# A change to a kernel

A Trainium2 kernel in raw Bass. Each change is traced through the code before it is run; then its result is given, and at the end why.

## The inputs

From the reference program:

~~~python
D_MODEL = 1024
BATCH = 1
SEQ = 2048
DEPTH = 1
DEC_BATCH = 8
DEC_SEQ = 4
PAST_LEN = 2048
PAGE_SIZE = 128
HEAD_DIM = 64
N_ATTN_HEADS = 8
ATTN_WIDTH = N_ATTN_HEADS * HEAD_DIM
CONV_WIDTH = D_MODEL - ATTN_WIDTH
CONV_KERNEL = 31
CONV_HIST = CONV_KERNEL - 1
IN_WIDTH = 3 * ATTN_WIDTH + 2 * CONV_WIDTH
DILATED_PATTERNS = ((128, 1), (512, 4), (2048, 16))
WINDOW_MAX = max(w for w, _ in DILATED_PATTERNS)
NUM_BUCKETS = 32
MAX_DISTANCE = WINDOW_MAX
D_FF = 4 * D_MODEL
N_MOD = 6
EPS = 1e-6
kernel_name = "hybrid_dilated_attn_conformer_conv_step"
_drawn_inputs = setup_inputs
def setup_inputs(seed: int = 0) -> dict:
    key = jax.random.key(seed)
    ks = jax.random.split(key, 24)
    f32 = jnp.float32
    winc = min(WINDOW_MAX, PAST_LEN)
    nrm = lambda k, shape, s: s * jax.random.normal(k, shape, f32)
    return {
        "x_prompt": nrm(ks[0], (BATCH, SEQ, D_MODEL), 1.0),
        "x_sample": nrm(ks[1], (DEC_BATCH, DEC_SEQ, D_MODEL), 1.0),
        "cache_k": nrm(ks[2], (DEPTH, DEC_BATCH, winc, N_ATTN_HEADS, HEAD_DIM), 1.0),
        "cache_v": nrm(ks[3], (DEPTH, DEC_BATCH, winc, N_ATTN_HEADS, HEAD_DIM), 1.0),
        "state_conv": nrm(ks[4], (DEPTH, DEC_BATCH, CONV_HIST, CONV_WIDTH), 0.5),
        "c_prompt": nrm(ks[5], (BATCH, D_MODEL), 1.0),
        "c_sample": nrm(ks[6], (DEC_BATCH, D_MODEL), 1.0),
        "rel_bias": nrm(ks[7], (NUM_BUCKETS, N_ATTN_HEADS), 0.5),
        "norm1_g": 1.0 + nrm(ks[8], (DEPTH, D_MODEL), 0.02),
        "norm2_g": 1.0 + nrm(ks[9], (DEPTH, D_MODEL), 0.02),
        "w_ada": nrm(ks[10], (DEPTH, D_MODEL, N_MOD * D_MODEL), 0.5 * D_MODEL ** -0.5),
        "b_ada": nrm(ks[11], (DEPTH, N_MOD * D_MODEL), 0.02),
        "w_in": nrm(ks[12], (DEPTH, D_MODEL, IN_WIDTH), D_MODEL ** -0.5),
        "q_norm_g": 1.0 + nrm(ks[13], (DEPTH, HEAD_DIM), 0.02),
        "k_norm_g": 1.0 + nrm(ks[14], (DEPTH, HEAD_DIM), 0.02),
        "conv_dw": nrm(ks[15], (DEPTH, CONV_KERNEL, CONV_WIDTH), CONV_KERNEL ** -0.5),
        "conv_dw_b": nrm(ks[16], (DEPTH, CONV_WIDTH), 0.02),
        "conv_ln_g": 1.0 + nrm(ks[17], (DEPTH, CONV_WIDTH), 0.02),
        "conv_ln_b": nrm(ks[18], (DEPTH, CONV_WIDTH), 0.02),
        "w_pw2": nrm(ks[19], (DEPTH, CONV_WIDTH, CONV_WIDTH), CONV_WIDTH ** -0.5),
        "w_o": nrm(ks[20], (DEPTH, D_MODEL, D_MODEL), D_MODEL ** -0.5),
        "w_ff1": nrm(ks[21], (DEPTH, D_MODEL, D_FF), D_MODEL ** -0.5),
        "w_ff2": nrm(ks[22], (DEPTH, D_FF, D_MODEL), D_FF ** -0.5),
    }
def setup_inputs(seed=0):
    import zlib
    import numpy as np
    out = dict(_drawn_inputs(seed))
    spreads = {}
    factors = {'rel_bias': 4.233,
     'norm1_g': 2.864,
     'norm2_g': 6.217,
     'q_norm_g': 30.769,
     'k_norm_g': 8.587,
     'conv_dw_b': 8.0,
     'conv_ln_g': 27.521,
     'conv_ln_b': 70.684}
    for name, (base, spread) in spreads.items():
        noise = np.random.default_rng([zlib.crc32(name.encode()), seed]).standard_normal(out[name].shape)
        drawn = base * np.exp(spread * noise) if base else spread * noise
        out[name] = jnp.asarray(drawn.astype(out[name].dtype))
    for name, factor in factors.items():
        out[name] = (out[name] * factor).astype(out[name].dtype)
    return out
~~~

## The kernel

This version passes the check below. Parts that the changes do not touch are left out, as marked.

~~~python
from contextlib import ExitStack
import numpy as np
import concourse.bass as bass
from concourse import mybir
F32 = mybir.dt.float32
F32R = mybir.dt.float32r
U32 = mybir.dt.uint32
I32 = mybir.dt.int32
ALU = mybir.AluOpType
ACT = mybir.ActivationFunctionType
AX = mybir.AxisListType
P = 128
# ... lines 13 to 15 left out
NT = SEQ // P
# ... lines 17 to 19 left out
H, DH = 8, 64
AW = H * DH
# ... lines 22 to 32 left out
EPS = 1e-6
# ... lines 34 to 40 left out
def rows_of(i):
    return P if i < NT else NS
# ... lines 43 to 79 left out
def build(nc, I, O):
# ... lines 81 to 98 left out
    with whole:
# ... lines 100 to 107 left out
        def keep(name, shape, dt=F32):
            return whole.enter_context(nc.sbuf_tensor(name, shape, dt))
# ... lines 110 to 148 left out
        def rsqrt(v, step, y, a, t):
            step(v.tensor_scalar(t.bitcast(U32), a.bitcast(U32), 1, None, ALU.logical_shift_right))
            step(v.tensor_scalar(y.bitcast(I32), t.bitcast(I32), -1.0, float(MAGIC), ALU.mult, ALU.add))
            for _ in range(3):
                step(v.scalar_tensor_tensor(out=t, in0=y, scalar=-0.5, in1=y, op0=ALU.mult, op1=ALU.mult))
                step(v.tensor_tensor(t, t, a, ALU.mult))
                step(v.scalar_tensor_tensor(out=y, in0=t, scalar=1.5, in1=y, op0=ALU.add, op1=ALU.mult))
# ... lines 156 to 165 left out
        with conv:
# ... lines 167 to 170 left out
            def cv(name, shape, dt=F32):
                return conv.enter_context(nc.sbuf_tensor(name, shape, dt))
# ... lines 173 to 191 left out
            def ff_load_up(sp, f, slot, half):
                src = I["w_ff1"][0, :, f * P:(f + 1) * P].rearrange("(k p) c -> p k c", p=P)
                sp.dma_start(ff_raw[:, slot, half * D:(half + 1) * D].rearrange("p (k c) -> p k c", k=KT), src).then_inc(ff_w_ld[slot], 16)
# ... lines 195 to 203 left out
            def load_qk_w(sp, k):
                sp.dma_start(w_ring4[:, k % 4], I["w_in"][0, k * P:(k + 1) * P, 0:2 * AW]).then_inc(qk_w_ld[k % 4], 16)
# ... lines 206 to 213 left out
            def fr(name, shape, dt=F32):
                return front.enter_context(nc.sbuf_tensor("vu_" + name, shape, dt))
# ... lines 216 to 225 left out
            ssq = fr("ssq", [P, NT + 1])
            rs_a = fr("rs_a", [P, 2])
            rs_t = fr("rs_t", [P, 2])
            z_ps = [front.enter_context(nc.psum_tensor(f"vu_z_ps{i}", [P, 512], F32)) for i in range(4)]
# ... lines 230 to 236 left out
            with ExitStack() as st:
                def sb(name, shape, dt=F32):
                    return st.enter_context(nc.sbuf_tensor(name, shape, dt))
                def ps(name, shape, dt=F32):
                    return st.enter_context(nc.psum_tensor(name, shape, dt))
# ... lines 242 to 286 left out
                rs_done, gain_done = sem("rs_done"), sem("gain_done")
# ... lines 288 to 292 left out
                with nc.Block() as block:
# ... lines 294 to 337 left out
                    def _(act):
# ... lines 339 to 365 left out
                        def square(i):
                            act.wait_ge(x_ld[i], 16)
                            if i == 0:
                                act.wait_ge(cT_pe, 1)
                                act.wait_ge(v0, 1)
                            else:
                                act.wait_ge(sq_done, 1)
                            act.activation(x_sq, x_in[:, i], ACT.Square, accum_out=ssq[:, i:i + 1]).then_inc(sq_done, 1)
                        def norm_x(i):
                            act.wait_ge(rs_done, 1)
# ... lines 376 to 413 left out
                    def _(pe):
# ... lines 415 to 419 left out
                        def partial(n):
# ... lines 421 to 423 left out
                            for half in range(2):
                                for j in range(4):
                                    k = 4 * half + j
                                    mm = pe.matmul(mod_ps[n % 2][32 * j:32 * j + 32, :], cT[:, k], w_ring[n % NW][:, k], start=half == 0, stop=half == 1)
# ... lines 428 to 442 left out
                        def table(g):
# ... lines 444 to 447 left out
                            if g < 3:
                                pe.matmul(tb_ps[g % 2][0:H, 0:RW], rel33[:], hotP[:, g * RW:(g + 1) * RW], start=True, stop=True).then_inc(tb_pe, 1)
# ... lines 450 to 484 left out
                    def _(v):
                        step = Chain(v, v0)
                        step(v.memset(ssq[:], 1.0))
                        step(v.memset(cT[:], 0.0))
                        v.wait_ge(sig_done, 1)
                        v.tensor_tensor(c_sb, c_sb, sig_c, ALU.mult).then_inc(silu_done, 1)
# ... lines 491 to 498 left out
                        for t in range(DS):
                            ins = v.tensor_scalar(pairE[:, :, :, t], relS[:].unsqueeze(1).to_broadcast([P, 4, H]), ownT[:, t:t + 1], None, ALU.mult)
                        step(ins)
                        v.sem_inc(rel_ready, 1)
# ... lines 503 to 505 left out
                        v.sem_inc(vec_done, 1)
                        def table(g):
                            v.wait_ge(tb_pe, g + 1)
                            if g < 3:
                                v.tensor_copy(biasB[:, g * RW:(g + 1) * RW], tb_ps[g % 2][0:H, 0:RW]).then_inc(tb_done, 1)
# ... lines 511 to 516 left out
                        def shifted(n):
# ... lines 518 to 520 left out
                            v.sem_inc(sel_d, 1)
# ... lines 522 to 535 left out
                        step(v.scalar_tensor_tensor(out=gain1[:], in0=modT[:, M_SC1:M_SC1 + 8, :], scalar=1.0,
                                                    in1=vecT[:, V_N1:V_N1 + 8].unsqueeze(2).to_broadcast([P, KT, 9]),
                                                    op0=ALU.add, op1=ALU.mult))
                        v.sem_inc(gain_done, 1)
                        v.wait_ge(sq_done, 2)
                        step(v.tensor_scalar(rs_a[:], ssq[:, 0:2], 1.0 / D, EPS, ALU.mult, ALU.add))
                        rsqrt(v, step, rstd1[:, 0:2], rs_a[:], rs_t[:])
                        v.sem_inc(rs_done, 1)
# ... lines 544 to 556 left out
            with ExitStack() as st:
                def sb(name, shape, dt=F32):
                    return st.enter_context(nc.sbuf_tensor("vu_" + name, shape, dt))
                def ps(name, shape, dt=F32):
                    return st.enter_context(nc.psum_tensor("vu_" + name, shape, dt))
# ... lines 562 to 566 left out
                v_sb = sb("v_sb", [P, 2, AW])
# ... lines 568 to 578 left out
                sq_done, rs_done = sm("sq_done"), sm("rs_done")
# ... lines 580 to 582 left out
                z_pe, hv = sm("z_pe"), sm("hv")
# ... lines 584 to 588 left out
                with nc.Block() as block:
                    @block.sync
                    def _(sp):
                        def load_x(i):
# ... lines 593 to 595 left out
                            sp.dma_start(x_in[0:rows_of(i), i % 2], src).then_inc(x_ld[i % 2], 16)
                        def load_q(d):
                            if d >= 4:
                                sp.wait_ge(q_pe, d - 3)
                            q, half = divmod(d, 2)
                            src = I["w_ada"][0, half * 4 * P:(half + 1) * 4 * P, 2 * D + q * QC:2 * D + (q + 1) * QC]
                            sp.dma_start(q_slot(d), src.rearrange("(k p) n -> p k n", p=P)).then_inc(q_ld[d % 4], 16)
                        def store_h(i):
# ... lines 604 to 606 left out
                            n = rows_of(i)
# ... lines 608 to 655 left out
                    def _(pool):
                        for i in (2, 5, 8):
                            pool.wait_ge(z_pe, NC * i)
                            copy_cache(pool, i // 3)
                        for h in range(H):
                            if h % 2 == 0:
                                pool.wait_ge(z_pe, NC * (9 + h // 2))
                            pool.dma_start(bias_d[h], brow_d[h:h + 1].to_broadcast([P, 3 * RW])).then_inc(rep_out, 16)
                        pool.wait_ge(rep_out, 16 * H)
                    @block.scalar
                    def _(act):
                        def square(i):
                            n = rows_of(i)
                            act.wait_ge(x_ld[i % 2], 16 * (i // 2))
                            act.activation(x_nrm[0:n], x_in[0:n, i % 2], ACT.Square, accum_out=ssq[0:n, i:i + 1]).then_inc(sq_done, 1)
                        def squares(i):
                            act.wait_ge(xt_pe, i)
                            act.wait_ge(x_nrmd, i)
                            square(i)
                            if i + 1 <= NT:
                                act.wait_ge(sq_done, i - 1)
                                square(i + 1)
                        def norm_x(i):
                            n = rows_of(i)
                            if i >= 2:
                                act.wait_ge(rs_done, i // 2)
# ... lines 682 to 693 left out
                        def split_hi(i):
                            n = rows_of(i)
                            act.wait_ge(h_done, i + 1)
                            if i >= 2:
                                act.wait_ge(z_pe, NC * (i - 1))
                                act.wait_ge(hs_out[i % 2], 32 * (i // 2))
                            act.activation(h_hi[:, i % 2, :, 0:n], h_full[:, :, 0:n], ACT.Copy).then_inc(hi_done, 1)
                        def outputs(i):
                            n = rows_of(i)
                            if i >= 2:
                                act.wait_ge(v_out[i % 2], 16 * (i // 2))
                            act.wait_ge(z_pe, 3 * i + 1)
                            act.activation(v_sb[0:n, i % 2], z_ps[(3 * i) % 4][0:n], ACT.Copy).then_inc(v_done, 1)
                            act.wait_ge(z_pe, 3 * i + 3)
                            if i >= 2:
                                act.wait_ge(glu_done, i - 1)
                            act.activation(gate[0:n, i % 2], z_ps[(3 * i + 2) % 4][0:n], ACT.Sigmoid).then_inc(gate_done, 1)
                        act.sem_inc(x_nrmd, 2)
                        act.sem_inc(h_done, 2)
                        act.sem_inc(hi_done, 2)
                        for i in range(2):
                            act.sem_inc(x_ld[i], 16)
# ... lines 716 to 733 left out
                    def _(v):
                        step = Chain(v, hv)
                        def split_lo(i):
                            n = rows_of(i)
# ... lines 738 to 740 left out
                        def modulate_sample():
                            v.wait_ge(xt_pe, NT + 1)
                            for k in range(KT):
                                view = h_full[:, k, 0:NS].rearrange("p (b t) -> p b t", t=DS)
                                step(v.tensor_tensor(view, xt_ps[:, k, 0:NS].rearrange("p (b t) -> p b t", t=DS),
                                                     gain1[:, k, 0:DB].unsqueeze(2).to_broadcast([P, DB, DS]), ALU.mult))
                                ins = v.tensor_tensor(view, view, modT[:, M_SH1 + k, 0:DB].unsqueeze(2).to_broadcast([P, DB, DS]), ALU.add)
                            ins.then_inc(h_done, 1)
                        def early(ops):
                            for s, j in ops:
# ... lines 751 to 756 left out
                                if j == TAPS - 1:
                                    step.need(step.last)
                                    v.sem_inc(dw_done, 1)
# ... lines 760 to 769 left out
                        def inverse(i):
                            m = min(2, NT + 1 - i)
                            v.wait_ge(sq_done, i + m - 2)
                            step(v.tensor_scalar(rstd1[:, i:i + m], ssq[:, i:i + m], 1.0 / D, EPS, ALU.mult, ALU.add))
                            step(v.tensor_copy(rs_a[:, 0:m], rstd1[:, i:i + m]))
                            rsqrt(v, step, rstd1[:, i:i + m], rs_a[:, 0:m], rs_t[:, 0:m])
                            v.sem_inc(rs_done, 1)
# ... lines 777 to 782 left out
                        v.sem_inc(lo_done, 2)
                        v.memset(gluT[:, :, 0:HIST], 0.0)
                        inverse(2)
                        for i in range(NT + 1):
                            n = rows_of(i)
# ... lines 788 to 793 left out
                            v.tensor_tensor(glu[0:n, i % 2], z_ps[(3 * i + 1) % 4][0:n], gate[0:n, i % 2], ALU.mult).then_inc(glu_done, 1)
# ... lines 795 to 818 left out
                        step(v.scalar_tensor_tensor(out=gain2[:], in0=modT[:, M_SC2:M_SC2 + 8, :], scalar=1.0,
                                                    in1=vecT[:, V_N2:V_N2 + 8].unsqueeze(2).to_broadcast([P, KT, 9]),
                                                    op0=ALU.add, op1=ALU.mult))
                    @block.tensor
                    def _(pe):
                        def turn_x(i):
                            n = rows_of(i)
# ... lines 826 to 831 left out
                        def products(i, columns):
                            n = rows_of(i)
                            pe.wait_ge(lo_done, i + 1)
                            for c in columns:
                                g = NC * i + c
                                if g >= 4:
                                    pe.wait_ge(glu_done, (g - 4) // 3 + 1)
                                z = z_ps[g % 4][0:n, :]
                                for k in range(KT):
                                    hi, lo = h_hi[:, i % 2, k, 0:n], h_lo[:, i % 2, k, 0:n]
                                    cols = slice(c * 512, (c + 1) * 512)
                                    pe.matmul(z, hi, w_hi[:, k, cols], start=k == 0, stop=False)
                                    pe.matmul(z, hi, w_lo[:, k, cols], start=False, stop=False)
                                    mm = pe.matmul(z, lo, w_hi[:, k, cols], start=False, stop=k == KT - 1)
                                mm.then_inc(z_pe, 1)
                        def turn_glu(i):
                            n = rows_of(i)
# ... lines 849 to 854 left out
                        def partial(q):
                            if q >= 1:
                                pe.wait_ge(sel_d, q)
                            for half in range(2):
                                d = 2 * q + half
                                pe.wait_ge(q_ld[d % 4], 16 * (d // 4 + 1))
                                for j in range(4):
                                    mm = pe.matmul(q_ps[32 * j:32 * j + 32, 0:QC], cT[:, 4 * half + j], q_slot(d)[:, j], start=half == 0, stop=half == 1)
# ... lines 863 to 881 left out
                        pe.sem_inc(xt_pe, 2)
                        pe.sem_inc(z_pe, NC)
                        products(1, (0,))
                        turn_hist(0)
                        partial(0)
                        products(1, (1,))
# ... lines 888 to 890 left out
                        products(1, (2,))
# ... lines 892 to 894 left out
                        for i in range(2, NT + 1):
# ... lines 896 to 899 left out
                            products(i, range(NC))
# ... lines 901 to 907 left out
            def right(name, shape):
                return first.enter_context(nc.sbuf_tensor(name, shape, F32, side="right"))
# ... lines 910 to 933 left out
            with ExitStack() as st:
                def sb(name, shape, dt=F32):
                    return st.enter_context(nc.sbuf_tensor("qk_" + name, shape, dt))
                def ps(name, shape, dt=F32):
                    return st.enter_context(nc.psum_tensor("qk_" + name, shape, dt))
# ... lines 939 to 941 left out
                w_hi = sb("w_hi", [P, KT, 2 * AW], F32R)
                w_lo = sb("w_lo", [P, KT, 2 * AW], F32R)
# ... lines 944 to 947 left out
                tile_at = [NT, NT - 1] + list(range(NT - 1))
                sqr = sb("sqr", [P, 2 * AW])
                nrm = sb("nrm", [P, 2, 2 * AW])
                kgain = sb("kgain", [P, DH])
                qgain = sb("qgain", [P, 1])
                ssq = sb("ssq", [P, 2 * H])
                rsq = sb("rsq", [P, 2, 2 * H])
                tmp = sb("tmp", [P, 2 * H])
# ... lines 956 to 958 left out
                z_ps = [ps(f"z_ps{i}", [P, 512]) for i in range(6)]
# ... lines 960 to 962 left out
                w_hid, w_lod, z_pe, hv, cv_d = sm("w_hi_done"), sm("w_lo_done"), sm("z_pe"), sm("hv"), sm("cv_done")
                sqr_done, red_done, z_free, nrm_done, t_pe, t_done = (
                    sm("sqr_done"), sm("red_done"), sm("z_free"), sm("nrm_done"), sm("t_pe"), sm("t_done"))
                k_out, t_out = [stored["k_out0"], stored["k_out1"]], [sm("t_out0"), sm("t_out1")]
                dw_done, dw_out, rs_done = sm("dw_done"), sm("dw_out"), sm("rs_done")
# ... lines 968 to 972 left out
                with nc.Block() as block:
                    @block.sync
                    def _(sp):
                        def load_h(u):
                            if u >= HB:
                                sp.wait_ge(z_pe, 2 * (u - HB + 1))
                            for part, tile in ((0, h_hi), (1, h_lo)):
                                sp.dma_start(tile[u % HB].bitcast(F32), hs_d[tile_at[u], part]).then_inc(h_ld[u % HB], 16)
                        def store_k(u):
                            sp.wait_ge(nrm_done, u + 1)
                            i = tile_at[u]
                            if i < NT:
                                sp.dma_start(O["new_k_prompt"][0, 0, i * P:(i + 1) * P].rearrange("t h d -> t (h d)"),
                                             nrm[:, u % 2, AW:]).then_inc(k_out[u % 2], 16)
                            else:
                                for b in range(DB):
                                    sp.dma_start(O["new_k_sample"][0, b, WINC - DS:WINC].rearrange("t h d -> t (h d)"),
                                                 nrm[DS * b:DS * b + DS, u % 2, AW:]).then_inc(k_out[u % 2], 16)
                        def store_t(u):
                            i = tile_at[u]
                            n = rows_of(i)
                            sp.wait_ge(t_done, u + 1)
                            c0 = int(i < NT)
                            sp.dma_start(qt_d[:, c0:4, i * P:i * P + n], qkT[:, u % 2, 0, c0:4, 0:n]).then_inc(t_out[u % 2], 16)
                            sp.dma_start(kt_d[:, c0:4, i * P:i * P + n], qkT[:, u % 2, 1, c0:4, 0:n]).then_inc(t_out[u % 2], 16)
                        load_h(2)
                        for k in range(4, KT):
                            sp.wait_ge(w_lod, k - 3)
                            load_qk_w(sp, k)
                        for half in range(2):
                            sp.dma_start(qgain[half * DH:(half + 1) * DH, :], I["q_norm_g"][0].rearrange("(d o) -> d o", o=1)).then_inc(gain_in, 16)
                        sp.dma_start(kgain[:], I["k_norm_g"].to_broadcast([P, DH])).then_inc(gain_in, 16)
                        for u in range(NT + 1):
                            if u + HB <= NT:
                                load_h(u + HB)
                            if u == 6:
                                for h in range(2):
                                    sp.dma_start(first_b[:, h:h + 1], bias_rows(h, 0, 1)).then_inc(first_in, 16)
                                for p in range(3):
                                    for src, dst in by_block(value_rows(0), p, first_v[:, p]):
                                        sp.dma_start(dst, src).then_inc(first_in, 16)
                            if u >= 1:
                                store_k(u - 1)
                            if u >= 3:
                                store_t(u - 3)
                        sp.wait_ge(dw_done, 1)
                        sp.dma_start(dw_d[:, :, SEQ:TOK], dwS[:]).then_inc(dw_out, 16)
                        store_k(NT)
                        for u in range(NT - 2, NT + 1):
                            store_t(u)
                        sp.wait_ge(dw_out, 16)
                        sp.wait_ge(k_out[0], 16 * (8 + DB))
                        sp.wait_ge(k_out[1], 16 * 8)
                        sp.wait_ge(t_out[0], t_stored(NT + 2))
                        sp.wait_ge(t_out[1], t_stored(NT + 1))
                        sp.wait_ge(first_in, 16 * 8)
                    @block.gpsimd
                    def _(pool):
                        for i in (2, 5, 8):
                            pool.wait_ge(z_pe, 2 * i)
# ... lines 1033 to 1039 stand in the diff
                            if u == 0:
                                act.wait_ge(gain_set, 1)
                            act.wait_ge(t_pe, 2 * u + 1)
                            i = tile_at[u]
                            c0 = int(i < NT)
# ... lines 1045 to 1069 stand in the diff
                        for k in range(KT):
                            act.wait_ge(qk_w_ld[k % 4], 16 * (k // 4 + 1))
# ... lines 1072 to 1083 stand in the diff
                        def head_norms(u):
                            n = rows_of(tile_at[u])
                            v.wait_ge(sqr_done, u + 1)
                            ins = v.tensor_reduce(ssq[0:n], sqr[0:n].rearrange("p (h d) -> p h d", d=DH), AX.X, ALU.add)
                            ins.then_inc(red_done, 1)
                            v.wait_ge(red_done, u + 1)
                            step(v.tensor_scalar(ssq[0:n], ssq[0:n], 1.0 / DH, EPS, ALU.mult, ALU.add))
                            if u >= 2:
# ... lines 1092 to 1100 stand in the diff
                            v.wait_ge(w_hid, k + 1)
                            v.tensor_tensor(w_lo[:, k], w_ring4[:, k % 4], w_hi[:, k].bitcast(F32), ALU.subtract).then_inc(w_lod, 1)
                        v.wait_ge(gain_in, 16 * 3)
                        v.tensor_scalar(qgain[:], qgain[:], -float(DH) ** -0.5, None, ALU.mult).then_inc(gain_set, 1)
                        view = lambda t: t[:].rearrange("p c (b t) -> p c b t", t=DS)
                        for j in range(TAPS):
                            w = tapT[:, j * CC:(j + 1) * CC].unsqueeze(2).unsqueeze(3).to_broadcast([P, CC, DB, DS])
                            if j == 0:
                                step(v.tensor_tensor(view(dwS), gluS[:, :, :, j:j + DS], w, ALU.mult))
                                step(v.tensor_tensor(dwS[:], dwS[:], vecT[:, V_CB:V_CB + CC].unsqueeze(2).to_broadcast([P, CC, NS]), ALU.add))
                            else:
                                step(v.tensor_tensor(view(dwT), gluS[:, :, :, j:j + DS], w, ALU.mult))
# ... lines 1113 to 1130 stand in the diff
                                for k in range(KT):
                                    if u == 0 and c == 0:
                                        pe.wait_ge(w_lod, k + 1)
                                    hi, lo = h_hi[u % HB][:, k, 0:n], h_lo[u % HB][:, k, 0:n]
                                    cols = slice(c * 512, (c + 1) * 512)
                                    pe.matmul(z, hi, w_hi[:, k, cols], start=k == 0, stop=False)
                                    pe.matmul(z, hi, w_lo[:, k, cols], start=False, stop=False)
                                    mm = pe.matmul(z, lo, w_hi[:, k, cols], start=False, stop=k == KT - 1)
# ... lines 1139 to 1155 stand in the diff
            both.close()
            with ExitStack() as st:
                def sb(name, shape, dt=F32):
                    return st.enter_context(nc.sbuf_tensor("pa_" + name, shape, dt))
                def ps(name, shape, dt=F32):
                    return st.enter_context(nc.psum_tensor("pa_" + name, shape, dt))
                def sm(name):
                    return sem("pa_" + name)
                PAIRS = H // 2
                bias = sb("bias", [P, H - 2, 3, 2 * NB])
                first_b2 = sb("first_b2", [P, 2, 2, 2 * NB])
                qT = [first_q, sb("qT", [P, SEQ])]
                kT = [first_k, sb("kT", [P, SEQ])]
                vp = [first_v, sb("vp", [P, 3, NT, P])]
                def bias_of(h, p):
                    if h < 2:
                        return first_b2[:, h, p - 1] if p else first_b[:, h]
                    return bias[:, h - 2, p]
# ... lines 1174 to 1181 left out
                stat = sb("stat", [P, 3, NT, 2, H])
# ... lines 1183 to 1198 left out
                def turned(eng, u):
                    if by_act(u):
                        eng.wait_ge(ta_done, (u + 1) // 4)
                    else:
                        eng.wait_ge(tv_done, u + 1 - (u + 1) // 4)
                def tokens(p, t, prev):
# ... lines 1205 to 1207 left out
                    return slice(first, first + (count - 1) * d + 1, d)
# ... lines 1209 to 1213 left out
                with nc.Block() as block:
# ... lines 1215 to 1253 left out
                    def _(pool):
                        step = Chain(pool, cv_d)
                        def late_pair(i):
                            j, c = divmod(i, CC)
                            step(pool.tensor_scalar(tap_x[:], gluT[:, c, j + SEQ - LATE:j + SEQ], tap(j, c), None, ALU.mult))
# ... lines 1259 to 1263 left out
                        pool.sem_inc(dw_done, 1)
                    @block.tensor
                    def _(pe):
                        def scores(u):
# ... lines 1268 to 1271 left out
                            for hh in range(2):
                                if u >= 2:
                                    pe.wait_ge(s_done, 2 * (u - 2) + hh + 1)
                                part = slice(hh * DH, hh * DH + DH)
                                pe.matmul(s_ps(u, hh)[:, 0:(1 + prev) * NB], qT[b][part, tokens(p, t, 0)], kT[b][part, tokens(p, t, prev)],
                                          start=True, stop=True).then_inc(s_pe, 1)
                        def turn(u):
                            prev = has_prev(*units[u][1:3])
                            pe.wait_ge(e_done, 2 * u + 2)
                            if u >= 2:
                                turned(pe, u - 2)
# ... lines 1283 to 1286 left out
                        def weigh(u):
# ... lines 1288 to 1291 left out
                            turned(pe, u)
                            if u >= 1:
                                pe.wait_ge(oT_done, u)
                            for j in range(1 + prev):
                                for hh in range(2):
                                    part = slice(hh * DH, hh * DH + DH)
# ... lines 1298 to 1314 left out
                    def copy_turned(eng, u, copy, done):
                        cols = slice(0, (1 + has_prev(*units[u][1:3])) * NB)
# ... lines 1317 to 1321 left out
                    def _(v):
                        for u in range(N + 6):
                            if u < N:
                                hp, p, t = units[u]
                                prev = has_prev(p, t)
                                cols = slice(0, (1 + prev) * NB)
# ... lines 1328 to 1346 left out
                    def _(act):
                        for u in range(N + 6):
# ... lines 1349 to 1353 left out
                            if u < N:
                                hp, p, t = units[u]
                                cols = slice(0, (1 + has_prev(p, t)) * NB)
# ... lines 1357 to 1368 left out
        mx_stat = lent.enter_context(nc.sbuf_tensor("mx_stat", [P, NT, 3, 2, H], F32))
        mx_acc = lent.enter_context(nc.sbuf_tensor("mx_acc", [P, 2, 3, AW], F32))
        mx_dwt = lent.enter_context(nc.sbuf_tensor("mx_dwt", [P, 2, CC, P], F32))
        o_r = lent.enter_context(nc.sbuf_tensor("sa_o_r", [P, 2, DH], F32))
        with ExitStack() as st:
            def sb(name, shape, dt=F32):
                return st.enter_context(nc.sbuf_tensor("sa_" + name, shape, dt))
            def ps(name, shape, dt=F32):
                return st.enter_context(nc.psum_tensor("sa_" + name, shape, dt))
# ... lines 1378 to 1384 left out
            vn = sb("vn", [P, G, 2, 4, AW])
            vnew = sb("vnew", [DS, DB, AW])
# ... lines 1387 to 1389 left out
            mask = sb("mask", [P, H])
            probT = sb("probT", [P, 8, P])
            probN = sb("probN", [DS, P])
            o_m = sb("o_m", [P, AW])
# ... lines 1394 to 1403 left out
            S_KEYS = (slice(0, 512), slice(1024, 1536))
            S_NEW = (slice(512, 512 + DS), slice(1024 - DS, 1024))
            S_OF = (slice(0, SKEYS), slice(0, SKEYS), slice(1024 - DS, 1536))
# ... lines 1407 to 1409 left out
            with nc.Block() as block:
                @block.sync
                def _(sp):
# ... lines 1413 to 1433 left out
                    def store_o(g):
                        sp.wait_ge(o_done, g + 1)
                        for j in range(G):
                            b = G * g + j
                            sp.dma_start(os_d[DS * b:DS * b + DS].rearrange("t (h d) -> h t d", d=DH),
# ... lines 1439 to 1446 left out
                    sp.dma_start(wl_raw, I["w_o"][0, AW:D, :].rearrange("(k p) c -> p k c", p=P)).then_inc(wl_in, 16)
# ... lines 1448 to 1452 left out
                def _(pool):
# ... lines 1454 to 1456 left out
                    for c in range(4):
                        for hh in range(2):
                            part = slice(hh * DH, hh * DH + DH)
# ... lines 1460 to 1463 left out
                def _(pe):
# ... lines 1465 to 1492 left out
                    def values(g):
# ... lines 1494 to 1503 left out
                        for a in range(2):
# ... lines 1505 to 1509 left out
                            for m in range(4):
                                for j in range(G):
                                    part = slice(32 * j, 32 * j + 32)
                                    mm = pe.matmul(o_ps[part, :], probT[:, 4 * a + m, part], vn[:, j, a, m, :], start=a == 0 and m == 0, stop=a == 1 and m == 3)
                            if a == 0:
                                if g == 0:
                                    pe.wait_ge(b_in, 32)
                                for j in range(G):
                                    part = slice(32 * j, 32 * j + 32)
# ... lines 1519 to 1529 left out
                def _(v):
# ... lines 1531 to 1537 left out
                    def soften(g):
# ... lines 1539 to 1546 left out
                        v.sem_inc(s_read, 1)
                        step(v.tensor_reduce(mins[:, 3:4], mins[:, 0:3], AX.X, ALU.min))
                        v.sem_inc(s_min, 1)
# ... lines 1550 to 1553 left out
                        step(v.tensor_reduce(mins[:, 7:8], mins[:, 4:7], AX.X, ALU.add))
# ... lines 1555 to 1562 left out
                    def gather(g):
                        v.wait_ge(o_pe, g + 1)
                        step(v.scalar_tensor_tensor(out=o_m[:].rearrange("p (h d) -> p h d", d=DH), in0=o_ps[:].rearrange("p (h d) -> p h d", d=DH),
                                                    scalar=mins[:, 7:8], in1=mask[:].unsqueeze(2).to_broadcast([P, H, DH]), op0=ALU.mult, op1=ALU.mult))
                        v.tensor_reduce(o_r[:, g], o_m[:].rearrange("p (h d) -> p d h", d=DH), AX.X, ALU.add).then_inc(o_done, 1)
# ... lines 1568 to 1599 left out
        with ExitStack() as st:
            def sb(name, shape, dt=F32):
                return st.enter_context(nc.sbuf_tensor("mx_" + name, shape, dt))
            def ps(name, shape, dt=F32):
                return st.enter_context(nc.psum_tensor("mx_" + name, shape, dt))
# ... lines 1605 to 1613 left out
            least = sb("least", [P, NT, H])
            fac = sb("fac", [P, NT, 3, H])
            total = sb("total", [P, NT, H])
            o_n = sb("o_n", [P, AW])
# ... lines 1618 to 1636 left out
            z_ps = [ps(f"z_ps{i}", [P, 512]) for i in range(2)]
            h_ps = ps("h_ps", [P, KT, P])
            sems = ("fac_x w_hid w_lod wt_pe wt_d wf_pe wf_hi wf_lo gate_in fac_e fac_d dw_pe yn_d y_pe ya_d yg_d yf_d yhi_d ylo_d a_pe o_half o_d mhi_d mlo_d "
                    "z_pe upd_d x1_d_ sq_d rs2_d x1n_d h_pe h2_d_ mv_ x1q").split()
# ... lines 1641 to 1645 left out
            def fold(g):
                m, half = divmod(g, 2)
                return m, slice(half * 512, (half + 1) * 512)
            fold_ps = [f_ps, z_ps[0], z_ps[1]]
            with nc.Block() as block:
                @block.sync
                def _(sp):
                    def load_conv(i):
                        n = rows_of(i)
# ... lines 1655 to 1657 left out
                    def load_acc(i):
                        n = rows_of(i)
                        t = slice(i * P, i * P + n)
# ... lines 1661 to 1667 left out
                    def load_x(i):
                        n = rows_of(i)
                        t = slice(i * P, i * P + n)
# ... lines 1671 to 1684 left out
                    for i in range(2, NT + 1):
# ... lines 1686 to 1689 left out
                        if i == 10:
                            sp.wait_ge(S["wf_pe"], NF)
                            for u in range(2):
                                for half in range(2):
                                    ff_load_up(sp, half * (FF // P // 2) + u, u, half)
# ... lines 1695 to 1706 left out
                def _(pool):
                    def merge(i):
                        n = rows_of(i)
                        if i < NT:
# ... lines 1711 to 1713 left out
                            view = acc[:, i % 2].rearrange("p a (h d) -> p (a h) d", d=DH)
                            pool.tensor_tensor(view, view, fac[:, i].rearrange("p a h -> p (a h)").unsqueeze(2).to_broadcast([P, 3 * H, DH]),
                                               ALU.mult).then_inc(S["o_half"], 1)
# ... lines 1717 to 1726 left out
                    def residual(i):
                        n = rows_of(i)
# ... lines 1729 to 1743 left out
                def _(act):
                    def swish(i):
# ... lines 1746 to 1755 left out
                        if i >= 2:
                            act.wait_ge(S["z_pe"], 2 * (i - 1))
                        act.activation(m_hi[:, i % 2, 4:8, 0:n], y_a[:, :, 0:n], ACT.Copy).then_inc(S["yhi_d"], 1)
                    def split_mix(i):
                        n = rows_of(i)
                        act.wait_ge(S["a_pe"], i + 1)
                        if i >= 2:
                            act.wait_ge(S["z_pe"], 2 * (i - 1))
# ... lines 1764 to 1767 left out
                    def square(i):
                        n = rows_of(i)
                        act.wait_ge(S["x1_d_"], i + 1)
                        if i >= 1:
                            act.wait_ge(S["rs2_d"], i)
                            act.wait_ge(S["x1q"], i)
                        act.activation(x1_sq[0:n], x1[0:n, i % 2], ACT.Square, accum_out=rs2[0:n, 1:2]).then_inc(S["x1q"], 1)
# ... lines 1775 to 1811 left out
                def _(v):
# ... lines 1813 to 1816 left out
                    def layer_norm(i):
# ... lines 1818 to 1825 left out
                        v.tensor_scalar(y_n[0:n], dw_ps[0:n], mv[0:n, 0:1], ln[0:n, 1:2], ALU.subtract, ALU.mult).then_inc(S["yn_d"], 1)
                    def gate_y(i):
                        n = rows_of(i)
                        v.wait_ge(S["yg_d"], i + 1)
                        v.tensor_tensor(y_a[:, :, 0:n], y_a[:, :, 0:n], y_g[:, :, 0:n], ALU.mult).then_inc(S["yf_d"], 1)
# ... lines 1831 to 1834 left out
                    def update(i, c):
# ... lines 1836 to 1839 left out
                        v.wait_ge(S["z_pe"], 2 * i + c + 1)
                        v.tensor_tensor(upd[0:n, c * 512:(c + 1) * 512], z_ps[c][0:n], gate[0:n, c * 512:(c + 1) * 512], ALU.mult).then_inc(S["upd_d"], 1)
                    def second_norm(i):
# ... lines 1843 to 1848 left out
                        v.sem_inc(S["rs2_d"], 1)
# ... lines 1850 to 1853 left out
                    def norm2(i):
# ... lines 1855 to 1858 left out
                        v.tensor_scalar(x1n[0:n], x1[0:n, i % 2], rs2[0:n, 0:1], None, ALU.mult).then_inc(S["x1n_d"], 1)
# ... lines 1860 to 1869 left out
                    v.sem_inc(S["fac_e"], 1)
# ... lines 1871 to 1880 left out
                    v.sem_inc(S["fac_d"], 1)
# ... lines 1882 to 1917 left out
                def _(pe):
# ... lines 1919 to 1942 left out
                    def project(i, c):
# ... lines 1944 to 1959 left out
                        mm.then_inc(S["z_pe"], 1)
# ... lines 1961 to 2003 left out
        with ExitStack() as st:
            def sb(name, shape, dt=F32):
                return st.enter_context(nc.sbuf_tensor("ff_" + name, shape, dt))
            def ps(name, shape, dt=F32):
                return st.enter_context(nc.psum_tensor("ff_" + name, shape, dt))
# ... lines 2009 to 2125 left out
            def a_place(e):
                b, r = divmod(e, 8)
                j, t = divmod(r, 4)
                half, c = (((0, 0), (0, 1), (1, 1), (1, 0)) if is_plain(b) else ((0, 0), (1, 1), (0, 1), (1, 0)))[t]
# ... lines 2130 to 2163 left out
            with nc.Block() as block:
                @block.sync
                def _(sp):
                    def load_unit(U):
# ... lines 2168 to 2174 left out
                        else:
                            dst = ff_raw[:, U % 2].rearrange("p (f c) -> p f c", f=FB)
                            for half in range(2):
                                r0 = (half * (FF // P // 2) + 2 * blk) * P
                                src = I["w_ff2"][0, r0:r0 + 2 * P, (t - 2) * 512:(t - 1) * 512].rearrange("(f p) c -> p f c", p=P)
                                sp.dma_start(dst[:, 2 * half:2 * half + 2], src).then_inc(w_ld[U % 2], 16)
# ... lines 2181 to 2307 left out
                def _(act):
# ... lines 2309 to 2345 left out
                    def a_high(e):
# ... lines 2347 to 2355 left out
                        act.activation(z[t][:, 0:w], z[t][:, 0:w], ACT.Square).then_inc(sq_d, 1)
# ... lines 2357 to 2697 left out
    arrays, ins, outs = {}, {}, {}
# ... lines 2699 to 2702 left out
        ins[name] = nc.dram_tensor(f"in_{name}_dram", a.shape, mybir.dt.from_np(a.dtype), kind="ExternalInput").ap()
# ... lines 2704 to 2708 left out
~~~

## The check

Each version is built for the chip and then run in the instruction-level simulator with its race detector on. The run must end, and the outputs must be finite and agree with the reference within bounds. A version can fail by a data race, a semaphore race, a deadlock, NaN or inf, wrong values, a read of memory that it has not written, or a refusal by the build. The simulator fills memory that was never written with NaN and refuses most reads of bytes that still belong to an earlier tile.

## Change 1, to the kernel above

~~~diff
--- before.py
+++ after.py
@@ -1033,7 +1033,7 @@
                             copy_cache(pool, 3 + i // 3)
                     @block.scalar
                     def _(act):
-                        def turned(u):
+                        def turned_queries(u):
                             n = rows_of(tile_at[u])
                             if u >= 2:
                                 act.wait_ge(t_out[u % 2], t_stored(u))
@@ -1045,25 +1045,30 @@
                             act.activation(qkT[:, u % 2, 0, c0:4, 0:n], t_ps[:, 0, c0:4, 0:n], ACT.Copy, scale=qgain[:, 0:1])
                             if c0:
                                 act.activation(first_q[:, i * P:(i + 1) * P], t_ps[:, 0, 0], ACT.Copy, scale=qgain[:, 0:1])
+                        def turned_keys(u):
+                            n = rows_of(tile_at[u])
+                            i = tile_at[u]
+                            c0 = int(i < NT)
                             act.wait_ge(t_pe, 2 * u + 2)
                             if c0:
                                 act.activation(first_k[:, i * P:(i + 1) * P], t_ps[:, 1, 0], ACT.Copy)
                             act.activation(qkT[:, u % 2, 1, c0:4, 0:n], t_ps[:, 1, c0:4, 0:n], ACT.Copy).then_inc(t_done, 1)
+                        def square(u, half):
+                            n = rows_of(tile_at[u])
+                            if u >= 1 and half == 0:
+                                act.wait_ge(red_done, u)
+                            act.wait_ge(z_pe, 2 * u + half + 1)
+                            return act.activation(sqr[0:n, half * AW:(half + 1) * AW], z_ps[(2 * u + half) % 6][0:n], ACT.Square)
                         def squares(u):
+                            square(u, 0)
+                            square(u, 1).then_inc(sqr_done, 1)
+                        def scaled(u, heads=range(2 * H)):
                             n = rows_of(tile_at[u])
-                            if u >= 1:
-                                act.wait_ge(red_done, u)
-                            for half in range(2):
-                                act.wait_ge(z_pe, 2 * u + half + 1)
-                                ins = act.activation(sqr[0:n, half * AW:(half + 1) * AW], z_ps[(2 * u + half) % 6][0:n], ACT.Square)
-                            ins.then_inc(sqr_done, 1)
-                        def scaled(u):
-                            n = rows_of(tile_at[u])
-                            act.wait_ge(rs_done, u + 1)
+                            act.wait_ge(rs_done, u + 1 + heads.start // H)
                             if u >= 2:
                                 act.wait_ge(t_pe, 2 * (u - 1))
                                 act.wait_ge(k_out[u % 2], k_stored(u - 2))
-                            for h in range(2 * H):
+                            for h in heads:
                                 z = z_ps[(2 * u + h // H) % 6][0:n, h % H * DH:(h % H + 1) * DH]
                                 ins = act.activation(nrm[0:n, u % 2, h * DH:(h + 1) * DH], z, ACT.Copy, scale=rsq[0:n, u % 2, h:h + 1])
                             ins.then_inc(z_free, 1)
@@ -1072,12 +1077,21 @@
                             act.activation(w_hi[:, k], w_ring4[:, k % 4], ACT.Copy).then_inc(w_hid, 1)
                         squares(0)
                         for u in range(NT + 1):
-                            scaled(u)
-                            if u + 1 <= NT:
+                            if u < NT:
+                                scaled(u)
+                            else:
+                                square(NT, 1).then_inc(sqr_done, 1)
+                                scaled(NT, range(H))
+                            if u + 1 < NT:
                                 squares(u + 1)
+                            if u + 1 == NT:
+                                square(NT, 0).then_inc(sqr_done, 1)
                             if u >= 1:
-                                turned(u - 1)
-                        turned(NT)
+                                turned_queries(u - 1)
+                                turned_keys(u - 1)
+                        turned_queries(NT)
+                        scaled(NT, range(H, 2 * H))
+                        turned_keys(NT)
                     @block.vector
                     def _(v):
                         step, cstep = Chain(v, hv), Chain(v, cv_d)
@@ -1092,9 +1106,19 @@
                                 v.wait_ge(z_free, u - 1)
                             rsqrt(v, step, rsq[0:n, u % 2], ssq[0:n], tmp[0:n])
                             v.sem_inc(rs_done, 1)
+                        def half_norms(half):
+                            heads = slice(half * H, (half + 1) * H)
+                            v.wait_ge(sqr_done, NT + 1 + half)
+                            v.tensor_reduce(ssq[:, heads], sqr[:, half * AW:(half + 1) * AW].rearrange("p (h d) -> p h d", d=DH), AX.X, ALU.add).then_inc(red_done, 1)
+                            v.wait_ge(red_done, NT + 1 + half)
+                            step(v.tensor_scalar(ssq[:, heads], ssq[:, heads], 1.0 / DH, EPS, ALU.mult, ALU.add))
+                            if half == 0:
+                                v.wait_ge(z_free, NT - 1)
+                            rsqrt(v, step, rsq[:, NT % 2, heads], ssq[:, heads], tmp[:, heads])
+                            v.sem_inc(rs_done, 1)
                         def key_gain(u):
                             n = rows_of(tile_at[u])
-                            v.wait_ge(z_free, u + 1)
+                            v.wait_ge(z_free, u + 1 + u // NT)
                             k_rows = nrm[0:n, u % 2, AW:].rearrange("p (h d) -> p h d", d=DH)
                             v.tensor_tensor(k_rows, k_rows, kgain[0:n].unsqueeze(1).to_broadcast([n, H, DH]), ALU.mult).then_inc(nrm_done, 1)
                         for k in range(KT):
@@ -1113,18 +1137,22 @@
                                 step(v.tensor_tensor(dwS[:], dwS[:], dwT[:], ALU.add))
                         v.sem_inc(dw_done, 1)
                         for u in range(NT + 1):
-                            head_norms(u)
+                            if u < NT:
+                                head_norms(u)
+                            else:
+                                half_norms(0)
+                                half_norms(1)
                             for o in range(QK_OPS * u // (NT - 1), QK_OPS * min(u + 1, NT - 1) // (NT - 1)):
                                 late_op(v, cstep, o)
                             key_gain(u)
                         cstep.need(cstep.last)
                     @block.tensor
                     def _(pe):
-                        def products(u):
+                        def products(u, columns=range(2)):
                             n = rows_of(tile_at[u])
                             if u >= 2:
                                 pe.wait_ge(h_ld[u % HB], 32 * ((u - 2) // HB + 1))
-                            for c in range(2):
+                            for c in columns:
                                 if u >= 3 and c == 0:
                                     pe.wait_ge(z_free, u - 2)
                                 z = z_ps[(2 * u + c) % 6][0:n, :]
@@ -1139,17 +1167,26 @@
                                 mm.then_inc(z_pe, 1)
                         def turn_qk(u):
                             n = rows_of(tile_at[u])
-                            pe.wait_ge(nrm_done, u + 1)
+                            if u < NT:
+                                pe.wait_ge(nrm_done, u + 1)
                             if u >= 1:
                                 pe.wait_ge(t_done, u)
                             for half in range(2):
+                                if u == NT:
+                                    if half == 0:
+                                        pe.wait_ge(z_free, NT + 1)
+                                    else:
+                                        pe.wait_ge(nrm_done, NT + 1)
                                 for c in range(4):
                                     mm = pe.transpose(t_ps[:, half, c, 0:n], nrm[0:n, u % 2, (4 * half + c) * P:(4 * half + c + 1) * P], ident[0:n, 0:n])
                                 mm.then_inc(t_pe, 1)
-                        for u in range(NT + 1):
+                        for u in range(NT):
                             products(u)
                             if u >= 2:
                                 turn_qk(u - 2)
+                        products(NT, (0,))
+                        turn_qk(NT - 2)
+                        products(NT, (1,))
                         turn_qk(NT - 1)
                         turn_qk(NT)
             end_stage()
~~~

### Trace

1. Hunks in order.
- ACT `turned` splits into `turned_queries` (t_out, t_pe 2u+1, qkT part 0, first_q) and `turned_keys` (t_pe 2u+2, first_k, qkT part 1, t_done).
- ACT `square(u, half)` is factored out. `scaled(u, heads)` waits `rs_done` at `u + 1 + heads.start // H` and increments `z_free` once per call.
- ACT main loop: the last tile's squares and scaling are issued by halves, and `scaled(NT, range(H, 2 * H))` comes after `turned_queries(NT)`.
- DVE `half_norms` handles u = NT (ssq, rsq, tmp halves; red_done, rs_done). `key_gain` waits `z_free` at `u + 1 + u // NT`.
- DVE loop calls `half_norms(0)` and `half_norms(1)` for u = NT.
- PE `products(u, columns)` is parameterised. `turn_qk(NT)` waits z_free before half 0 and nrm_done before half 1. The PE tail interleaves column 0, turn 14, column 1, turns 15 and 16.

2. Constants. SEQ/P gives NT = 16. `tile_at = [NT, NT - 1] + list(range(NT - 1))`, so u = 0 is the 32-row sample tile and u = 16 is tile 14, with 128 rows. The unsliced partitions in `half_norms` therefore match n = 128.

3. Squares. Do the counts on sqr_done meet? `squares(0..15)` give 16, `square(16, 0)` gives 17 and `square(16, 1)` gives 18. `half_norms` waits for 17 and 18. `square(16, 0)` waits `red_done` 16, so head_norms(15) has finished reading sqr. `square(16, 1)` writes the other column half and is issued after that wait on the same queue. The DVE read of half 0 and the ACT write of half 1 touch disjoint columns of SBUF. This holds.

4. PSUM banks of z. For u = 16 the slots are 32 % 6 = 2 and 33 % 6 = 3, last used by u = 13 (26 and 27). `pe.wait_ge(z_free, u - 2)` at c = 0 asks for 14, which scaled(0..13) supply. The c = 1 call has no new z_free wait, but follows c = 0 on PE's queue, whose wait already passed. While PE writes slot 3, ACT may read slot 2 in `square(16, 0)`; the tiles are [128, 512] fp32, one 2 KiB bank each, so no bank is shared.

5. Half statistics. `half_norms(0)` waits `z_free` NT - 1 = 15, meaning scaled(14) has finished with rsq slot 0. rs_done becomes 17, then 18. `scaled(16, range(8))` waits 17 + 0, and `range(8, 16)` waits 17 + 1. Each half of rsq is written before it is read. The reduce-to-tensor_scalar dependency is covered by `v.wait_ge(red_done, NT + 1 + half)`.

6. z_free. scaled(0..15) give 16, query heads give 17, key heads give 18. `turn_qk(16)` half 0 waits 17, so nrm columns 0:512 are complete. `key_gain(16)` waits 16 + 1 + 1 = 18. nrm_done then reaches 17, and half 1 waits `NT + 1` = 17. Counts agree; the order in which they can be reached is still to be run.

7. First trip, u = 0: `scaled(0)` waits rs_done 1, `squares(1)` waits red_done 1, no turn. A middle trip, u = 8: scaled(8) waits rs_done 9 and t_pe 14; squares(9); turned(7) waits t_pe 15 and 16. Same order of waits as the removed `turned`, since its two halves are called back to back.

8. Last trips on ACT. At u = 15: scaled(15) (rs_done 16, t_pe 28); `square(16, 0)` needs z_pe 33, which PE makes from `products(NT, (0,))` after turn 13; then turned(14) needs t_pe 29 and 30 from turn 14 (nrm_done 15, t_done 14). All are reachable. At u = 16: `square(16, 1)` needs z_pe 34, made after turn 14; `scaled(16, range(8))` needs rs_done 17, t_pe 30 and k_out[0] through store_k(14), which SP issues at its u = 15. Then turned(15) needs t_pe 32 and brings t_done to 16. z_free is 17 here.

9. Next on ACT is `turned_queries(16)`. It first runs `act.wait_ge(t_out[u % 2], t_stored(u))`, that is t_out[0] at t_stored(16). Which store fills it? The body of `t_stored` is left out, but its uses fix its meaning: the slot about to be rewritten, qkT[:, 0], was last stored by store_t(14), and the final waits use t_stored(18) on t_out[0] and t_stored(17) on t_out[1] for all stores of those parities. Slot 0's stores u = 0, 2, ..., 14 are eight, at two DMAs of 16 each: 256.

10. When does SP issue store_t(14)? Its loop ends at u = 16 with `if u >= 3: store_t(u - 3)`, so the last one inside is store_t(13). Slot 0 then has stores 0, 2, ..., 12: seven, or 224. After the loop come `sp.wait_ge(dw_done, 1)` (given by DVE before its loop), the dw store, then `store_k(NT)`, and only then `for u in range(NT - 2, NT + 1): store_t(u)`.

11. `store_k(16)` begins `sp.wait_ge(nrm_done, u + 1)`, so 17. The 17th increment is from `key_gain(16)`, which waits z_free 18. The 18th increment is from `scaled(NT, range(H, 2 * H))`, which stands after `turned_queries(NT)` in ACT's stream. Could anything else supply it? z_free is incremented only in `scaled`, and store_t(14) is the only remaining supplier of t_out[0] before 256. No printed line does either elsewhere.

12. The cycle is: ACT holds at t_out[0] >= 256; SP holds at nrm_done >= 17 ahead of store_t(14); DVE holds in key_gain(16) at z_free >= 18; ACT owes that increment behind its own wait. The Trainium skill's overview says each engine has its own instruction stream and synchronises only through semaphores, so a sequencer parked at a wait does not reach the later instruction in its program. In the old order `scaled(16)` came wholly before `turned(16)`, so nrm_done 17 arrived, store_k(16) passed and store_t(14) followed.

13. Is a weaker `t_stored(16)` possible, so that ACT passes? A value of 224 or less would let ACT overwrite qkT slot 0 before its DMA out, and would contradict the closing waits that count every store. The same function also guards every earlier tile of a passing kernel.

14. Remaining places. PE sits in turn_qk(16): half 0 gets z_free 17 and finishes t_pe 33, while half 1 waits nrm_done 17 and joins the stall. `scaled(NT, range(H, 2 * H))` repeats t_pe 30 and k_out waits already met. Operands keep their previous engines and memories, and no new tensor is allocated.

15. Weighing. Data ordering and counts in the split are sound, but the query turn of the last tile waits on a store that SP queues behind the last key store, and that key store depends on work ACT issues later. No timing avoids it. The expected failure is a hang.

Verdict before the run: it deadlocks (chance of passing: 4 in 100).

### Result

The version deadlocked.

~~~text
DeadlockException: Deadlock detected!
simulate(): machine quiescent with 14 timeline(s) still parked — deadlock:
  Core 0: DVE waits for ACT, ACT waits for SP, SP waits for DVE.
  Core 0: DVE is stuck at I-5442 (TensorTensor, kernel.py:1123): qk_z_free (Sem149) is 17 and must be >= 18. ACT I-4601 (Activation, kernel.py:1073) would add 1, but comes 11 instructions after I-4588, where ACT is stuck.
  Core 0: ACT is stuck at I-4588 (EventSemaphore, just before kernel.py:1045): qk_t_out0 (Sem153) is 224 and must be >= 256. SP I-4043 (DMACopy, kernel.py:996) would add 16, but comes 1 instruction after I-4041, where SP is stuck; 3 more instructions would add to it.
  Core 0: SP is stuck at I-4041 (DMACopy, kernel.py:985): qk_nrm_done (Sem150) is 16 and must be >= 17. DVE I-5442 (TensorTensor, kernel.py:1123) would add 1, but DVE is stuck at it.
  Core 0: PL is stuck at I-6484 (EventSemaphore, just before kernel.py:105): barrier_Pool_Activation_PE_DVE_SP_gather (Sem96) is 0 and must be >= 4. ACT I-6475 (Drain,
~~~

## Trying a fix

Steps 9 to 12 found this cycle: qk_t_out0 at 224 of 256, qk_nrm_done at 16 of 17, qk_z_free at 17 of 18. The repair must let SP issue store_t(NT - 2), which needs only t_done 15, before store_k(NT); ACT's split order stays.

~~~diff
--- before.py
+++ after.py
@@ -1018,6 +1018,7 @@
                         sp.wait_ge(dw_done, 1)
                         sp.dma_start(dw_d[:, :, SEQ:TOK], dwS[:]).then_inc(dw_out, 16)
+                        store_t(NT - 2)
                         store_k(NT)
-                        for u in range(NT - 2, NT + 1):
+                        for u in range(NT - 1, NT + 1):
                             store_t(u)
                         sp.wait_ge(dw_out, 16)
~~~

ACT's turned_keys(14) raises t_done to 15 before the last query turn, so store_t(14) can bring t_out[0] to 256 without nrm_done 17. ACT then supplies z_free 18 and the last key store follows. The number of stores and the closing counts stay the same. The remaining risk is a race in the halved tail that the deadlock hid; the halves use separate columns and PSUM banks, so it weighs little. Chance of passing: 93 in 100.

The patched version passed the check.

The run confirms that the cycle is gone and that the halved tail raises no race in the simulator; the patched version was not run on a chip. The patch cures the fault and gives up nothing: `store_k(NT)` now follows `t_done` 15, which ACT's order already put before the last key scaling. The forecast's separate PSUM banks rest partly on the left-out declaration of `t_ps`, so that part is likely.

## Why change 1 failed

The deciding rule is that each engine follows its own stream and meets the others only through semaphores. It comes from the Trainium skill's architecture overview; the skill's hang guide names unsatisfiable waits as a cause of hangs. Before the change, ACT ran all of `scaled(NT)` ahead of `turned(NT)`, which protected SP's tail order. A chip would likely hang too (not run).

The trace in hindsight. The forecast of a deadlock was right. Steps 9 to 12 decided it and hold. Steps 9 and 13 rested on the left-out body of `t_stored`, inferring its value from its uses; the result settles that. Step 14's place for PE, waiting on `nrm_done` in half 1, is not in the printed part of the message and stays likely. The first fault hid no second one: the patched version passed.

To carry over. When part of an engine's last-tile work is moved behind a wait, trace who supplies that wait and check that the supplier's queue has nothing ahead of it that needs the moved work, directly or through another engine, as `store_k(NT)` did here through DVE's `key_gain(NT)`. Epilogues, where the last tile's work is split or ordered differently from the loop, need this trace separately.
